# A change to a kernel

A Trainium2 kernel in Tile. Each change is traced through the code before it is run; then its result is given, and at the end why.

## The inputs

From the reference program:

~~~python
D_MODEL = 1024
BATCH = 1
SEQ = 2048
DEPTH = 1
CHUNK = 64
Q_BLOCK = 128
EPS = 1e-6
NEG = -1e30
A_HEADS = 6
A_NOPE = 64
A_ROPE = 32
A_V = 64
A_Q_RANK = 384
A_KV_RANK = 256
A_WIDTH = A_HEADS * A_V
ROPE_THETA = 10000.0
B_HEADS = 5
B_HD = 64
B_WIDTH = B_HEADS * B_HD
B_LEFT_CHUNKS = 8
B_BAND = (B_LEFT_CHUNKS + 1) * CHUNK
REL_CLIP = 128
C_HEADS = 5
C_HD = 64
C_WIDTH = C_HEADS * C_HD
FORGET_BIAS_INIT = 2.0
D_MIX = A_WIDTH + B_WIDTH + C_WIDTH
IN_SIZES = (A_Q_RANK, A_KV_RANK, A_ROPE, A_WIDTH,
            B_WIDTH, B_WIDTH, B_WIDTH, B_WIDTH,
            C_WIDTH, C_WIDTH, C_WIDTH, C_HEADS, C_WIDTH)
N_IN = (A_Q_RANK + A_KV_RANK + A_ROPE + A_WIDTH + 4 * B_WIDTH + 4 * C_WIDTH + C_HEADS)
kernel_name = "hybrid_mla_chunkband_fox_encoder"
_drawn_inputs = setup_inputs
def setup_inputs(seed: int = 0) -> dict:
    key = jax.random.key(seed)
    ks = jax.random.split(key, 16)
    f32 = jnp.float32
    x = jax.random.normal(ks[0], (BATCH, SEQ, D_MODEL), f32)
    c = jax.random.normal(ks[1], (BATCH, D_MODEL), f32)
    start = jax.random.randint(ks[2], (BATCH, 1), 0, 64, dtype=jnp.int32) * CHUNK
    positions = (start + jnp.arange(SEQ, dtype=jnp.int32)[None, :]).astype(jnp.int32)
    w_ada = jax.random.normal(ks[3], (DEPTH, D_MODEL, 3 * D_MODEL), f32) * D_MODEL ** -0.5
    b_ada = jax.random.normal(ks[4], (DEPTH, 3 * D_MODEL), f32) * 0.02
    norm_g = 1.0 + 0.02 * jax.random.normal(ks[5], (DEPTH, D_MODEL), f32)
    w_in = jax.random.normal(ks[6], (DEPTH, D_MODEL, N_IN), f32) * D_MODEL ** -0.5
    a_q_norm_g = 1.0 + 0.02 * jax.random.normal(ks[7], (DEPTH, A_Q_RANK), f32)
    a_w_uq = jax.random.normal(ks[8], (DEPTH, A_Q_RANK, A_HEADS * (A_NOPE + A_ROPE)), f32) * A_Q_RANK ** -0.5
    a_kv_norm_g = 1.0 + 0.02 * jax.random.normal(ks[9], (DEPTH, A_KV_RANK), f32)
    a_w_ukv = jax.random.normal(ks[10], (DEPTH, A_KV_RANK, A_HEADS * (A_NOPE + A_V)), f32) * A_KV_RANK ** -0.5
    b_rel_bias = 0.2 * jax.random.normal(ks[11], (DEPTH, B_HEADS, 2 * REL_CLIP + 1), f32)
    c_forget_b = FORGET_BIAS_INIT + 0.1 * jax.random.normal(ks[12], (DEPTH, C_HEADS), f32)
    w_out = jax.random.normal(ks[13], (DEPTH, D_MIX, D_MODEL), f32) * D_MIX ** -0.5
    final_g = 1.0 + 0.02 * jax.random.normal(ks[14], (D_MODEL,), f32)
    return {"x": x, "c": c, "positions": positions, "w_ada": w_ada, "b_ada": b_ada,
            "norm_g": norm_g, "w_in": w_in, "a_q_norm_g": a_q_norm_g, "a_w_uq": a_w_uq,
            "a_kv_norm_g": a_kv_norm_g, "a_w_ukv": a_w_ukv, "b_rel_bias": b_rel_bias,
            "c_forget_b": c_forget_b, "w_out": w_out, "final_g": final_g}
def setup_inputs(seed=0):
    import zlib
    import numpy as np
    out = dict(_drawn_inputs(seed))
    spreads = {}
    factors = {'b_ada': 3.2,
     'norm_g': 5.762,
     'a_q_norm_g': 8.0,
     'a_kv_norm_g': 8.0,
     'b_rel_bias': 7.492,
     'c_forget_b': 5.321,
     'final_g': 2.899}
    for name, (base, spread) in spreads.items():
        noise = np.random.default_rng([zlib.crc32(name.encode()), seed]).standard_normal(out[name].shape)
        drawn = base * np.exp(spread * noise) if base else spread * noise
        out[name] = __import__('jax').numpy.asarray(drawn.astype(out[name].dtype))
    for name, factor in factors.items():
        out[name] = (out[name] * factor).astype(out[name].dtype)
    return out
~~~

## The kernel

This version passes the check below. Parts that the changes do not touch are left out, as marked.

~~~python
import math
from contextlib import ExitStack
import concourse.bass as bass
import concourse.tile as tile
from concourse import mybir
from concourse._compat import with_exitstack
F32 = mybir.dt.float32
F32R = mybir.dt.float32r
BF16 = mybir.dt.bfloat16
I32 = mybir.dt.int32
AF = mybir.ActivationFunctionType
ALU = mybir.AluOpType
# ... lines 13 to 16 left out
D = 1024
NT = S // 128
HT = 1024
# ... lines 20 to 25 left out
O_BQ, O_BK, O_BV, O_BG = 1056, 1376, 1696, 2016
O_CQQ, O_CK, O_CV, O_CF, O_CG = 2336, 2656, 2976, 3296, 3301
def _groups():
    g = [("L0", list(range(0, 384))), ("L1", list(range(384, 672)))]
    g.append(("VB", list(range(O_BV, O_BV + 320))))
    g.append(("VC", list(range(O_CV, O_CV + 326))))
    for h in range(BH):
        g.append((f"QB{h}", list(range(O_BQ + 64 * h, O_BQ + 64 * h + 64)) + list(range(O_BK + 64 * h, O_BK + 64 * h + 64))))
    for h in range(CH):
        g.append((f"QC{h}", list(range(O_CQQ + 64 * h, O_CQQ + 64 * h + 64)) + list(range(O_CK + 64 * h, O_CK + 64 * h + 64))))
    for i in range(3):
        g.append((f"GA{i}", list(range(O_AG + 128 * i, O_AG + 128 * i + 128))))
    gates = list(range(O_BG, O_BG + 320)) + list(range(O_CG, O_CG + 320))
    for i in range(5):
        g.append((f"G{i}", gates[128 * i:128 * i + 128]))
# ... lines 41 to 49 left out
def kernel_body(ctx: ExitStack, tc: tile.TileContext, a: dict, out: bass.AP):
    nc = tc.nc
    V, A, G, T = nc.vector, nc.scalar, nc.gpsimd, nc.tensor
    dma = nc.sync.dma_start
    const = ctx.enter_context(tc.tile_pool(name="const", bufs=1))
    small = ctx.enter_context(tc.tile_pool(name="small", bufs=4))
    big = ctx.enter_context(tc.tile_pool(name="big", bufs=1))
# ... lines 57 to 59 left out
    def pst(tag, bufs=2):
        return ps.tile([128, 512], F32, tag=tag, name=tag, bufs=bufs)
    def opool(name, bufs=2, side="left"):
# ... lines 63 to 67 left out
    def load_const(name, shape, dt=F32):
        t = const.tile(shape, dt, name="c_" + name)
        dma(out=t, in_=a[name])
# ... lines 71 to 84 left out
    def rotary(pool):
# ... lines 86 to 92 left out
        for e in (9, 21):
            q = math.floor(rest * 2.0 ** e) / 2.0 ** e
            parts.append(q)
            rest -= q
        parts.append(rest)
# ... lines 98 to 104 left out
        V.tensor_tensor(nl, n, nh, op=ALU.subtract)
# ... lines 106 to 114 left out
        V.tensor_tensor(cr, cr, red, op=ALU.add)
        for src, dst in ((red, sin_t), (cr, cos_t)):
            V.tensor_scalar(src, src, PI, -PI, op0=ALU.min, op1=ALU.max)
            A.activation(dst, src, AF.Sin)
    th = const.tile([128, 8], F32, name="th0")
    A.activation(th, c_sb, AF.Tanh, scale=0.5)
    V.scalar_tensor_tensor(th, in0=th, scalar=1.0, in1=c_sb, op0=ALU.add, op1=ALU.mult)
    V.tensor_scalar(cact, th, 0.5, 0.0, op0=ALU.mult, op1=ALU.add)
    def rsqrt(v, n, nm, r=None):
        y = col(nm + "y", n)
        G.tensor_tensor(y, v, mhalf[:, 0:n], op=ALU.pow)
        t = col(nm + "t", n)
        G.tensor_tensor(t, y, y, op=ALU.mult)
        G.tensor_tensor(t, t, v, op=ALU.mult)
        G.tensor_scalar(t, t, -0.5, 1.5, op0=ALU.mult, op1=ALU.add)
        r = col(nm + "r", n) if r is None else r
        G.tensor_tensor(r, y, t, op=ALU.mult)
        return r
    def evac_split(dst_hi, dst_lo, src, scale=None):
        if scale is None:
            A.activation(dst_hi, src, AF.Copy)
            V.tensor_tensor(dst_lo, src, dst_hi.bitcast(F32), op=ALU.subtract)
        else:
            A.activation(dst_hi, src, AF.Copy, scale=scale)
            V.scalar_tensor_tensor(dst_lo, in0=src, scalar=scale, in1=dst_hi.bitcast(F32), op0=ALU.mult, op1=ALU.subtract)
    def load_x(i, xt):
        dma(out=xt, in_=a["x"][128 * i:128 * i + 128, :])
        return xt
    def x_norm(xt, sq, r):
        ss, vv = col("xss"), col("xvv")
        A.activation(sq, xt, AF.Square, accum_out=ss)
        G.tensor_scalar(vv, ss, 1.0 / D, EPS, op0=ALU.mult, op1=ALU.add)
        rsqrt(vv, 1, "xr", r)
    def h_units(hT, x_of, xn_of, tmp_of, ptag, norms=None):
        pairs = []
        for p2 in range(4):
            xns = []
            def norm(j, p2=p2, xns=xns):
# ... lines 153 to 160 left out
                xns.append(xn)
            def turn(k, p2=p2, xns=xns, box={}):
# ... lines 163 to 169 left out
                A.activation(tmp, tp, AF.Identity, scale=sc1[:, k:k + 1], bias=shf[:, k:k + 1])
# ... lines 171 to 173 left out
                (V, G)[k % 2].tensor_tensor(h[:, 1, k, 256 * p2:256 * p2 + 256], tmp, hi.bitcast(F32), op=ALU.subtract)
            pairs.append([lambda j=j, f=norm: f(j) for j in range(2)] + [lambda k=k, f=turn: f(k) for k in range(8)])
# ... lines 176 to 185 left out
    with opool("ada", 2, "right") as pool:
        mod = pst("mx")
        for c in range(2):
            acc = pool.tile([128, D], F32, tag="acc", name="acc")
            if c == 1:
# ... lines 191 to 193 left out
                dma(out=posi, in_=a["positions"])
                dma(out=inv, in_=a["inv_freq"].to_broadcast([128, 16]))
                rotary(pool)
            for k in range(8):
                wa = pool.tile([128, D], F32, tag="wa", name="wa", bufs=8)
                dma(out=wa, in_=a["w_ada"][128 * k:128 * k + 128, D * c:D * c + D])
# ... lines 200 to 209 left out
        V.scalar_tensor_tensor(sc1, in0=sc1, scalar=1.0, in1=ng, op0=ALU.add, op1=ALU.mult)
# ... lines 211 to 217 left out
    V.tensor_scalar(mt, tri, 1.0, BIG, op0=ALU.subtract, op1=ALU.mult)
    sel = const.tile([128, 4, 128], F32R, name="sel")
    raw = wr()
    dma(out=raw[:, 0:512], in_=a["sel"])
    V.tensor_copy(sel.rearrange("p j t -> p (j t)"), raw[:, 0:512])
    mpads = [const.tile([128, 128], F32R, name=f"mpad{i}") for i in range(2)]
    for t in mpads:
        G.memset(t.bitcast(F32), 0.0)
    def late_constants():
        tp = pst("mx")
        T.transpose(tp[:, 0:128], tri, ident)
        V.tensor_scalar(mtt, tp[:, 0:128], 1.0, BIG, op0=ALU.subtract, op1=ALU.mult)
    fbias = const.tile([128, CH], F32, name="fbias")
    dma(out=fbias, in_=a["c_forget_b"].to_broadcast([128, CH]))
    norms = const.tile([128, 8], F32, name="norms")
    latg = const.tile([128, 5], F32, name="latg")
    dma(out=latg[:, 0:3], in_=a["a_q_norm_g"])
    dma(out=latg[:, 3:5], in_=a["a_kv_norm_g"])
# ... lines 236 to 238 left out
    d_k = {(g, h, b): dr.tile([128, 512], F32R, name=f"dk{g}{h}{b}")
           for g, n, bs in (("B", BH, (1,)), ("C", CH, (0, 1))) for h in range(n) for b in bs}
# ... lines 241 to 249 left out
    def small_loads():
        for n in ("ek_a", "eq_a", "ek_b", "eq_b", "ek_c", "eq_c"):
            ext[n] = dr.tile(list(a[n].shape), F32R, name="d_" + n)
            dma(out=ext[n].bitcast(F32), in_=a[n])
        for h in range(BH):
            dma(out=d_e[h], in_=a["rel_e"][h:h + 1, :].to_broadcast([128, 384]))
            dma(out=d_er[h], in_=a["rel_er"][h:h + 1, :].to_broadcast([128, 384]))
    def dcopy(out, in_):
        dma(out=out.bitcast(F32), in_=in_.bitcast(F32))
    carry = const.tile([128, CH], F32, name="carry")
    V.memset(carry, 0.0)
    def gate_row(pool):
        box = {}
        def part(k):
            wa = wr()
            dma(out=wa, in_=a["w_ada"][128 * k:128 * k + 128, 2048:3072])
# ... lines 266 to 275 left out
    def gate_sum(pool, acc):
        bg = pool.tile([1, D], F32, tag="xn", name="bg", bufs=3)
        dma(out=bg, in_=a["b_gate"])
# ... lines 279 to 282 left out
        V.tensor_scalar(bg, bg, 0.5, 0.0, op0=ALU.mult, op1=ALU.add)
        dma(out=d_gate, in_=bg)
    def load_w(pool, grp, nm, bufs, eng):
# ... lines 286 to 288 left out
        for c in range(0, 8 * n, 1024):
            m = min(1024, 8 * n - c)
            raw = wr()
            dma(out=raw[:, 0:m], in_=a["w_in"][:, o + c:o + c + m])
            A.activation(hi[:, c:c + m], raw[:, 0:m], AF.Copy)
            eng.tensor_tensor(lo[:, c:c + m], raw[:, 0:m], hi[:, c:c + m].bitcast(F32), op=ALU.subtract)
        return [t.rearrange("p (k n) -> p k n", k=8) for t in (hi, lo)]
    def mm3_units(dst, terms):
        n = len(terms)
        def one(i):
            lh, ll, rh, rl = terms[i]
            T.matmul(dst, lhsT=lh, rhs=rh, start=i == 0, stop=False)
            T.matmul(dst, lhsT=lh, rhs=rl, start=False, stop=False)
            T.matmul(dst, lhsT=ll, rhs=rh, start=False, stop=i == n - 1)
        return [lambda i=i: one(i) for i in range(n)]
    def mm3(dst, terms):
        for u in mm3_units(dst, terms):
# ... lines 306 to 328 left out
    def store_v(pool, p, heads, first_parity, dst, t):
        vt = pool.tile([128, 6, 128], F32R, tag="vst", name="vst", bufs=2)
        src = p[:, 0:64 * heads].rearrange("p (h d) -> p h d", d=64)
        for par in range(2):
            s0 = (par + first_parity) % 2
            hs = src[:, s0::2, :]
            hi = vt[:, s0:heads:2, 64 * par:64 * par + 64]
            lo = vt[:, s0:heads:2, 64 - 64 * par:128 - 64 * par]
            evac_split(hi, lo, hs)
        dcopy(dst[:, :, t, :].rearrange("h p d -> p h d"), vt[:, 0:heads, :])
    class Spread:
        def __init__(self, units):
            self.units, self.at = units, 0
        def upto(self, share):
            n = len(self.units) if share >= 1 else int(len(self.units) * max(share, 0.0))
            while self.at < n:
                self.units[self.at]()
                self.at += 1
    def stage_lv(half, hT, wt_pool, h_pairs, h_done, first):
        wt = {}
        wt["L0"] = load_w(wt_pool, "L0", "wb", 1, V)
        with opool("lat", 1, "right") as lpool:
# ... lines 351 to 358 left out
            with opool("tmp", 2, "right") as pool:
                rest = latents(half, hT, wt, wt_pool, pool, lath, latl, h_pairs)
            h_done()
            with opool("upw", 1) as pool:
                return values(half, hT, wt, wt_pool, pool, lath, latl, rest, first)
    def latents(half, hT, wt, wt_pool, pool, lath, latl, h_pairs):
# ... lines 365 to 372 left out
        def norm(t, s, n):
            zl, ss = zls[t], ssq[t]
            vv = col("lvv")
            G.tensor_scalar(vv, ss[:, s:s + 1], 1.0 / n, EPS, op0=ALU.mult, op1=ALU.add)
# ... lines 377 to 385 left out
        def lat_kv(t):
# ... lines 387 to 391 left out
            ci, si = cos_t[:, half * 8 + t, :], sin_t[:, half * 8 + t, :]
# ... lines 393 to 398 left out
            V.tensor_tensor(kper[:, 0:16], t1[:, 0, :], t1[:, 1, :], op=ALU.subtract)
# ... lines 400 to 406 left out
        def turn_kpe(b):
# ... lines 408 to 412 left out
            V.tensor_tensor(kp[32:64, :], tp[0:32, :], kp[0:32, :].bitcast(F32), op=ALU.subtract)
            dcopy(d_kpe[half * 2 + b].rearrange("c r t -> (c r) t"), kp)
# ... lines 415 to 420 left out
        def run(steps, other=()):
            o = Spread(list(other))
            for i, u in enumerate(steps):
                u()
                o.upto((i + 1) / len(steps))
# ... lines 426 to 436 left out
        if half == 0:
            late_constants()
        run(turns(1))
    def forget_gate(half, work):
        box = {}
        fl, neg, ab, n, pe, s1, fw = [work[:, 40 * i:40 * i + 40] for i in range(7)]
        sums, fr = work[:, 0:80], work[:, 280:440]
        def chain():
# ... lines 445 to 458 left out
            V.tensor_scalar(ni.bitcast(I32), n, 127.0, -8388608.0, op0=ALU.subtract, op1=ALU.mult)
# ... lines 460 to 470 left out
            V.scalar_tensor_tensor(box["lf"], in0=q, scalar=-2.0, in1=neg, op0=ALU.mult, op1=ALU.subtract)
        def add_up():
# ... lines 473 to 485 left out
            V.tensor_tensor(frv[:, :, :, 1], f8, frf[:, :, :, 0], op=ALU.subtract)
            V.tensor_scalar(frv[:, :, :, 2], frf[:, :, :, 0], -1.0, 0.0, op0=ALU.mult, op1=ALU.add)
            V.tensor_scalar(frv[:, :, :, 3], frf[:, :, :, 1], -1.0, 0.0, op0=ALU.mult, op1=ALU.add)
        def rows(b, pool):
# ... lines 490 to 494 left out
            dcopy(d_f[half * 2 + b], frow)
        return fl, chain, add_up, rows
    def values(half, hT, wt, wt_pool, pool, lath, latl, rest, first):
        wt["VB"] = load_w(wt_pool, "VB", "wb", 1, V)
        fl, chain, add_up, rows = forget_gate(half, pool.tile([128, 440], F32, name="work", bufs=1))
        def val_c(t):
            p = proj_tok(hT, wt["VC"], t, 326)
            V.tensor_tensor(fl[:, 5 * t:5 * t + 5], p[:, 320:325], fbias, op=ALU.add)
            store_v(pool, p, 5, 1, d_vc[half * 2 + t // 4], t % 4)
        def val_b(t):
            p = proj_tok(hT, wt["VB"], t, 320)
            store_v(pool, p, 5, 0, d_vb[half * 2 + t // 4], t % 4)
        def wsplit(src, shape, nm):
# ... lines 508 to 512 left out
            for c in range(0, n, 1024):
                m = min(1024, n - c)
                raw = wr()
                dma(out=raw[:, 0:m], in_=src[:, c:c + m])
                A.activation(hi[:, c:c + m], raw[:, 0:m], AF.Copy)
                G.tensor_tensor(lo[:, c:c + m], raw[:, 0:m], hi[:, c:c + m].bitcast(F32), op=ALU.subtract)
# ... lines 519 to 533 left out
        w_first = load_w(wt_pool, first, "wb", 1, V)
        qst = wt_pool.tile([128, 6, 512], F32R, tag="wahi", name="qst", bufs=1)
        qps = wt_pool.tile([128, 2304], F32, tag="walo", name="qps", bufs=1)
        box = {"st": 0}
# ... lines 538 to 540 left out
        for b in range(2):
            gb = half * 2 + b
            bs = slice(512 * b, 512 * b + 512)
            def positionless(i, w, ks, dst):
# ... lines 545 to 549 left out
                for e in range(2):
                    dcopy(dst[2 * i + e, gb][:, 0:64, :].rearrange("c r t -> r c t"), st[64 * e:64 * e + 64])
            qpt = [qps[:, 192 * t:192 * t + 192] for t in range(4)]
            def rotate(t):
# ... lines 554 to 566 left out
                G.tensor_tensor(qp[:, :, 0, :], tt[:, 0], tt[:, 1], op=ALU.subtract)
                G.tensor_tensor(qp[:, :, 1, :], tt[:, 2], tt[:, 3], op=ALU.add)
# ... lines 569 to 581 left out
            qk = [lambda i=i, w=w, ks=ks, dst=dst: positionless(i, w, ks, dst) for i in range(3)
                  for w, ks, dst in ((w_qn, range(3), d_qa), (w_kn, range(3, 5), d_ka))]
# ... lines 584 to 587 left out
        made = [{}, {}]
        for b in range(2):
            for u in proj_feat_units(hT, lambda: w_first, b, made[b]):
                u()
        return made
    def m_rows(box, pm_of, dst):
# ... lines 594 to 597 left out
        def put():
            tp = pst("mx")
            T.transpose(tp[:, 0:128], box["mp"].bitcast(F32), ident)
            V.tensor_tensor(dst()[96:128, :].rearrange("p (j t) -> p j t", j=4),
# ... lines 602 to 604 left out
    def body_units(pool, kind, tb, par, scale, qk, V_of, sg_of, dst):
        if kind == "B":
            js = [j for j in range(max(0, 4 * tb - 4), 4 * tb + 4)]
            full = 4 * tb - 1 if tb else 0
            js.remove(full)
            js = [full] + js
        else:
            js = list(range(4 * tb + 4))
        box = {}
        o0, o1 = 64 * par, 64 * par + 64
        i0, i1 = 64 - o0, 128 - o0
        def scores(n):
            j = js[n]
            d = j - 4 * tb
            if d >= 0:
                v0, v1 = 128 * d, 512
            elif kind == "B":
                v0, v1 = 0, 128 * (d + 5)
            else:
                v0, v1 = 0, 512
            c0, c1 = v0, v1
            st = pst("st", 3)
            qk(st, j, c0, c1)
            p32 = pool.tile([128, 512], F32, tag="acc" if n == 0 else "p32", name="p32", bufs=2 if n == 0 else 4)
            ph = pool.tile([128, 512], F32R, tag="ph", name="ph", bufs=PB)
            A.activation(ph[:, v0:v1], st[:, v0:v1], AF.Exp, scale=scale)
            A.activation(p32[:, v0:v1], st[:, v0:v1], AF.Exp, scale=scale)
            A.activation(st[:, v0:v1], st[:, v0:v1], AF.Exp, scale=scale)
            box[n] = (st, p32, ph, c0, c1)
        def parts(n):
            st, p32, ph, c0, c1 = box[n]
            pl = pool.tile([128, 512], F32R, tag="pl", name="pl", bufs=PB)
            V.tensor_tensor(pl[:, c0:c1], st[:, c0:c1], ph[:, c0:c1].bitcast(F32), op=ALU.subtract)
            if n == 0:
                box["acc"] = p32
            else:
                acc = box["acc"]
                G.tensor_tensor(acc[:, c0:c1], acc[:, c0:c1], p32[:, c0:c1], op=ALU.add)
            box[n] = (ph, pl, c0, c1)
        def values(n):
            if n == 0:
                box["pv"] = pst("pv", 1)
            pv = box["pv"]
            ph, pl, c0, c1 = box.pop(n)
            vt = V_of(js[n])
            T.matmul(pv[:, c0:c1], lhsT=vt, rhs=ph[:, c0:c1], start=n == 0, stop=False)
            T.matmul(pv[:, c0:c1], lhsT=vt, rhs=pl[:, c0:c1], start=False, stop=n == len(js) - 1)
        def end():
            pv = box["pv"]
            ob = pool.tile([128, 512], F32, tag="oo", name="ob", bufs=2)
            A.activation(ob, pv, AF.Copy)
# ... lines 656 to 662 stand in the diff
            tp = pst("mx")
            s4 = pool.tile([128, 4], F32, tag="s4", name="s4")
            for t in range(4):
                T.transpose(tp[:, 128 * t:128 * t + 128], acc[:, 128 * t:128 * t + 128], ident)
            V.reduce_sum(s4, tp.rearrange("p (j k) -> p j k", j=4), axis=AX.X)
            rs = box["rs"] = pool.tile([128, 4], F32, tag="rs", name="rs")
            V.reciprocal(rs, s4)
        def gate():
# ... lines 671 to 679 stand in the diff
        return pool.tile([128, 512], F32R, tag=tag, name=tag, bufs=bufs)
    def load_v(pool, src, h):
        vt = pool.tile([128, 4, 128], F32R, tag="v", name="v", bufs=KB)
        dcopy(vt, src[h])
        return vt
    class Tiles:
        def __init__(self, pool, names):
            self.pool, self.names, self.w = pool, names, {}
            self.ahead(0)
        def ahead(self, n):
            if n < len(self.names) and self.names[n] not in self.w:
                self.w[self.names[n]] = load_w(self.pool, self.names[n], "w", 2, G if n > 1 else V)
        def get(self, name):
            return self.w[name]
        def used(self, name):
            self.ahead(self.names.index(name) + 1)
    def gate_units(pool, hT, grp, half, pend, key, tiles):
        units = [lambda: tiles.used(grp)]
        for b in (2 * half, 2 * half + 1):
            pb = {}
            units += proj_feat_units(hT, lambda: tiles.get(grp), b - 2 * half, pb)
            def fin(b=b, pb=pb):
                sg = pool.tile([128, 512], F32, tag="sg", name="sg", bufs=4)
                A.activation(sg, pb["p"], AF.Tanh, scale=0.5)
                V.scalar_tensor_tensor(sg, in0=sg, scalar=1.0, in1=pb["p"], op0=ALU.add, op1=ALU.mult)
                pend[key, b] = sg
            units.append(fin)
        return units
    class BCHead:
        def __init__(self, pool, half, hT, hp, pend, tiles):
            self.pool, self.half, self.hT, self.pend, self.tiles = pool, half, hT, pend, tiles
            self.kind, self.h = ("B", hp) if hp < 5 else ("C", hp - 5)
            self.pair, self.par = hp // 2, hp % 2
            self.blocks = [2 * half, 2 * half + 1]
            self.old = [] if half == 0 else ([1] if self.kind == "B" else [0, 1])
            self.kb, self.qb, self.vb = {}, {}, {}
            self.c8 = None
        def ext_k(self, b, k1):
            if self.kind == "B":
                dcopy(k1[64:128, :], ext["ek_b"][:, 512 * b:512 * b + 512])
            else:
                dcopy(k1[64:128, :], ext["ek_c"][:, :])
                dcopy(k1[66:68, :], d_f[b][4 * self.h + 2:4 * self.h + 4, :])
        def load_old(self):
            pool = self.pool
            for b in self.old:
                k1, k2 = slot(pool, "k1", KB), slot(pool, "k2", KB)
                src = d_k[self.kind, self.h, b]
                dcopy(k1[0:64, :], src[64:128, :])
                dcopy(k2, src)
                self.ext_k(b, k1)
                self.kb[b] = (k1, k2)
                self.vb[b] = load_v(pool, (d_vb if self.kind == "B" else d_vc)[b], self.h)
        def bias_load(self):
            pool, h = self.pool, self.h
            te = pool.tile([128, 256], F32, tag="te", name="te", bufs=1)
            dma(out=te, in_=bass.AP(tensor=d_e.tensor, offset=d_e[h].offset + 127, ap=[[383, 128], [1, 256]]))
            tb32 = pool.tile([128, 640], F32, tag="tb32", name="tb32", bufs=2)
            dma(out=tb32[:, 384:640], in_=bass.AP(tensor=d_er.tensor, offset=d_er[h].offset + 127, ap=[[383, 128], [1, 256]]))
            c8 = pool.tile([128, 1], F32, tag="c8", name="c8")
            dma(out=c8, in_=a["rel_er"][h:h + 1, 0:1].to_broadcast([128, 1]))
            self.tb32, self.c8, self.te = tb32, c8, te
        def bias(self):
            pool, te, tb32, c8 = self.pool, self.te, self.tb32, self.c8
            G.tensor_scalar(c8, c8, 8.0, 0.0, op0=ALU.mult, op1=ALU.add)
# ... lines 745 to 750 stand in the diff
            G.tensor_tensor(tel[:, 0:256], te, teh[:, 0:256].bitcast(F32), op=ALU.subtract)
            self.teh, self.tel = teh, tel
        def evac(self, b, p):
            pool = self.pool
            k1, k2 = slot(pool, "k1", KB), slot(pool, "k2", KB)
            q1, q2 = slot(pool, "q1", QB), slot(pool, "q2", QB)
            A.activation(q1[0:64, :], p[0:64, :], AF.Copy)
            A.activation(k1[0:64, :], p[64:128, :], AF.Copy)
            V.tensor_tensor(q2[64:128, :], p[0:64, :], q1[0:64, :].bitcast(F32), op=ALU.subtract)
            V.tensor_tensor(k2[0:64, :], p[64:128, :], k1[0:64, :].bitcast(F32), op=ALU.subtract)
            A.activation(k2[64:128, :], p[64:128, :], AF.Copy)
            A.activation(q2[0:64, :], p[0:64, :], AF.Copy)
            self.kb[b], self.qb[b] = (k1, k2), (q1, q2)
            if (self.kind, self.h, b) in d_k:
                dcopy(d_k[self.kind, self.h, b], k2)
            self.ext_k(b, k1)
            self.vb[b] = load_v(pool, (d_vb if self.kind == "B" else d_vc)[b], self.h)
            if self.kind == "B":
                dcopy(q1[64:96, :], ext["eq_b"][:, 512 * b:512 * b + 512])
            else:
                dcopy(q1[64:96, :], ext["eq_c"][:, :])
                dcopy(q1[64:66, :], d_f[b][4 * self.h:4 * self.h + 2, :])
        def fill(self, mid, made=None):
            grp = f"Q{self.kind}{self.h}"
# ... lines 775 to 790 stand in the diff
            nch = b + 1 if kind == "C" else (2 if b else 1)
            def piece(q, c):
                if "pm" not in box:
                    box["pm"] = pool.tile([128, 4, 4], F32, tag="pm", name="pm")
                pm = box["pm"]
                q1 = self.qb[b][0]
                lhs = q1[0:96, 128 * q:128 * q + 128]
                mx = pst("mx")
                if kind == "C":
                    n = 512 if c < b else 128 * (q + 1)
                    T.matmul(mx[:, 0:n], lhsT=lhs, rhs=kb[c][0][0:96, 0:n], start=True, stop=c < b)
                    if c == b:
                        T.matmul(mx[:, n - 128:n], lhsT=ident_b, rhs=mtt, start=False, stop=True)
                    V.reduce_max(pm[:, q, c:c + 1], mx[:, 0:n], axis=AX.X)
                    return
                if c == nch - 1:
                    kk, s, n = b, 0, 128 * (q + 1)
                    off = 640 - n
                else:
                    kk, s, n, off = b - 1, 128 * q, 128 * (4 - q), 0
                T.matmul(mx[:, 0:n], lhsT=lhs, rhs=kb[kk][0][0:96, s:s + n], start=True, stop=True)
                V.tensor_tensor_reduce(mx[:, 0:n], mx[:, 0:n], self.tb32[:, off:off + n], 1.0, -3e38,
                                       op0=ALU.add, op1=ALU.max, accum_out=pm[:, q, c:c + 1])
            return [lambda q=q, c=c: piece(q, c) for q in range(4) for c in range(nch)] + m_rows(
                box, lambda: box["pm"][:, :, 0:nch], lambda: self.qb[b][0])
        def qk(self, b, st, j, c0, c1):
            k1, k2 = self.kb[j // 4]
            q1, q2 = self.qb[b]
            ks = slice(128 * (j % 4), 128 * (j % 4) + 128)
            d = j - 4 * b
            T.matmul(st[:, c0:c1], lhsT=k2[:, ks], rhs=q2[:, c0:c1], start=True, stop=False)
            if self.kind == "C":
                if d >= 0:
                    T.matmul(st[:, 128 * d:128 * d + 128], lhsT=ident_b, rhs=mt, start=False, stop=False)
            elif d >= -1:
                r0, r1 = max(128 * d, 0), min(128 * d + 256, 512)
                s0 = r0 - 128 * d
                T.matmul(st[:, r0:r1], lhsT=ident_r, rhs=self.teh[:, s0:s0 + r1 - r0], start=False, stop=False)
                T.matmul(st[:, r0:r1], lhsT=ident_r, rhs=self.tel[:, s0:s0 + r1 - r0], start=False, stop=False)
            T.matmul(st[:, c0:c1], lhsT=k1[:, ks], rhs=q1[:, c0:c1], start=False, stop=True)
        def body(self, b):
            return body_units(self.pool, self.kind, b, self.par, 0.125,
                              lambda *x: self.qk(b, *x), lambda j: self.vb[j // 4][:, j % 4, :],
                              lambda: self.pend[self.pair, b], d_o[3 + self.pair, b])
    class AHead:
        kind = "A"
        def __init__(self, pool, half, hT, h, pend):
            self.pool, self.half, self.hT, self.h, self.pend = pool, half, hT, h, pend
            self.pair, self.par = h // 2, h % 2
            self.blocks = [2 * half, 2 * half + 1]
            self.kb, self.qb, self.vb = {}, {}, {}
        def load_kv(self, b):
            pool, h = self.pool, self.h
            k1, k2 = slot(pool, "k1", KB), slot(pool, "k2", KB)
            for c, k in ((0, k1), (1, k2)):
                dcopy(k[0:64, :], d_ka[h, b][c])
                dcopy(k[64:96, :], d_kpe[b][c])
            dcopy(k1[96:128, :], ext["ek_a"][:, 512 * b:512 * b + 512])
            self.kb[b] = (k1, k2)
            self.vb[b] = load_v(pool, d_va[b], h)
        def load_q(self, b):
            q1, q2 = slot(self.pool, "q1", QB), slot(self.pool, "q2", QB)
            for c, q in ((0, q1), (1, q2)):
                dcopy(q[0:96, :], d_qa[self.h, b][c])
            dcopy(q1[96:128, :], ext["eq_a"][:, 512 * b:512 * b + 512])
            self.qb[b] = (q1, q2)
        def fill(self, mid):
            units = [lambda b=b: self.load_kv(b) for b in range(2 * self.half + 1)]
            units.append(lambda: self.load_q(self.blocks[0]))
            units.append(lambda: self.load_kv(self.blocks[1]))
            units.append(lambda: self.load_q(self.blocks[1]))
            return units + mid
        def max_units(self, b):
            pool, box = self.pool, {}
            def piece(q, c):
                if "pm" not in box:
                    box["pm"] = pool.tile([128, 4, 4], F32, tag="pm", name="pm")
                n = 512 if c < b else 128 * (q + 1)
                mx = pst("mx")
                T.matmul(mx[:, 0:n], lhsT=self.qb[b][0][:, 128 * q:128 * q + 128], rhs=self.kb[c][0][:, 0:n], start=True, stop=True)
                V.reduce_max(box["pm"][:, q, c:c + 1], mx[:, 0:n], axis=AX.X)
            return [lambda q=q, c=c: piece(q, c) for q in range(4) for c in range(b + 1)] + m_rows(
                box, lambda: box["pm"][:, :, 0:b + 1], lambda: self.qb[b][1])
        def qk(self, b, st, j, c0, c1):
            k1, k2 = self.kb[j // 4]
            q1, q2 = self.qb[b]
            ks = slice(128 * (j % 4), 128 * (j % 4) + 128)
            T.matmul(st[:, c0:c1], lhsT=k2[0:96, ks], rhs=q1[0:96, c0:c1], start=True, stop=False)
            T.matmul(st[:, c0:c1], lhsT=k1[:, ks], rhs=q1[:, c0:c1], start=False, stop=False)
            T.matmul(st[:, c0:c1], lhsT=k1[:, ks], rhs=q2[:, c0:c1], start=False, stop=True)
        def body(self, b):
            return body_units(self.pool, "A", b, self.par, 96.0 ** -0.5,
                              lambda *x: self.qk(b, *x), lambda j: self.vb[j // 4][:, j % 4, :],
                              lambda: self.pend[("A", self.pair), b], d_o[self.pair, b])
    def load_wo(wo, k):
# ... lines 886 to 892 stand in the diff
            raw = wr()
            o32 = raw.rearrange("p (k t) -> p k t", k=8)
            for k in range(8):
                dma(out=o32[:, k, :], in_=d_o[k, b][:, 128 * t:128 * t + 128])
            oh = pool.tile([128, 1024], F32R, tag="whi", name="oh", bufs=2)
            ol = pool.tile([128, 1024], F32R, tag="wlo", name="ol", bufs=2)
            A.activation(oh, raw, AF.Copy)
            G.tensor_tensor(ol, raw, oh.bitcast(F32), op=ALU.subtract)
            xt = wr()
            dma(out=xt, in_=a["x"][128 * i:128 * i + 128, :])
            box.update(oh=oh.rearrange("p (k t) -> p k t", k=8), ol=ol.rearrange("p (k t) -> p k t", k=8), xt=xt)
        def run(c, k):
            if k == 0:
                box["p"] = pst("pj")
                sl = slice(512 * c, 512 * c + 512)
                box["u"] = mm3_units(box["p"], [(box["oh"][:, n, :], box["ol"][:, n, :], wo[:, 0, n, sl], wo[:, 1, n, sl]) for n in range(8)])
            box["u"][k]()
            if k == 7:
                sl = slice(512 * c, 512 * c + 512)
                y = pool.tile([128, 512], F32, tag="oo", name="y", bufs=2)
                V.tensor_tensor(y, box["p"], gate[c], op=ALU.mult)
                G.tensor_tensor(box["xt"][:, sl], y, box["xt"][:, sl], op=ALU.add)
        def end():
            xt = box["xt"]
            ss, vv = col("xss"), col("xvv")
# ... lines 918 to 934 stand in the diff
        def settle():
            if part:
                part.pop()()
            if len(behind) == LAG or behind and not todo[0]:
                values, end, t = behind.pop(0)
                values()
                if end:
                    end()
                    tail.extend((clock[0] + d, u) for d, u in zip((1, 3), t))
        def step(scores, share, maxima):
            settle()
            if scores:
                scores[0]()
                part.append(scores[1])
                behind.append(scores[2:])
                todo[0] -= 1
            while tail and tail[0][0] <= clock[0]:
                tail.pop(0)[1]()
            for spread, upto in zip((fill,) + maxima, share):
                spread.upto(upto)
            clock[0] += 1
        def tiles_of(body):
            units, end, t = body
            return [(*u[:2], u[2], end if n == len(units) - 1 else None, t) for n, u in enumerate(units)]
        todo = [10 ** 6]
        for n, head in enumerate(heads):
            nxt = heads[n + 1] if n + 1 < len(heads) else None
            fill = Spread(nxt.fill(mids.get(n, [])) if nxt else mids.get(n, []))
            b0, b1 = head.blocks
            m1 = Spread(head.max_units(b1))
            m2 = Spread(nxt.max_units(nxt.blocks[0])) if nxt else Spread([])
            u0, u1 = tiles_of(head.body(b0)), tiles_of(head.body(b1))
            n0, n1 = len(u0), len(u1)
            if not nxt:
# ... lines 969 to 975 stand in the diff
    hT = hT0
    for half in range(2):
        if half == 0:
            made = stage_lv(0, hT, wt_pool, [h0[0][2:]] + h0[1:], lambda: h0p.__exit__(None, None, None), "QB0")
            small_loads()
            wtp.__exit__(None, None, None)
        else:
            with opool("wt", 1) as wt_pool:
                made = stage_lv(1, hT, wt_pool, [], lambda: None, "QB0")
        KB = 4 + 2 * half
        with opool("xx") as pool:
            pend = {}
            for tag, n, bufs in (("sg", 512, 4), ("p32", 512, 4), ("k1", 512, KB), ("v", 512, KB), ("oo", 512, 2), ("q1", 512, QB),
                                 ("oa", 512, 2), ("ph", 512, PB), ("pl", 512, PB), ("k2", 512, KB), ("q2", 512, QB),
                                 ("whi", 1024, 2), ("wlo", 1024, 2)):
                pool.tile([128, n], F32 if tag in ("sg", "p32", "oo", "oa") else F32R, tag=tag, name=tag, bufs=bufs)
            if half == 0:
                order = ["B0", "B1", "A0", "A1", "B2", "B3", "A2", "A3", "B4", "C0", "C1", "C2", "C3", "C4", "A4", "A5"]
# ... lines 994 to 1000 stand in the diff
                    names.append("Q" + order[n + 1])
                if n in mid:
                    names.append(mid[n])
            tiles = Tiles(pool, names)
            def gates(grp):
                key = ("A", int(grp[2])) if grp[1] == "A" else int(grp[1])
                return gate_units(pool, hT, grp, half, pend, key, tiles)
            heads = [AHead(pool, half, hT, int(o[1]), pend) if o[0] == "A" else
                     BCHead(pool, half, hT, int(o[1]) + (5 if o[0] == "C" else 0), pend, tiles) for o in order]
            mids = {n: gates(g) for n, g in mid.items()}
            if half == 0:
                mids[3] = mids.get(3, []) + gate_row(pool)
                mids[7] = mids.get(7, []) + [lambda t=t: x_norm(load_x(8 + t, wr()), pool.tile([128, D], F32, tag="xn", name="sq", bufs=3),
                                              norms[:, t:t + 1]) for t in range(8)]
                nxt = []
                def next_h():
                    if not nxt:
                        nxt.append(big.tile([128, 2, 8, HT], F32R, tag="big", name="hT"))
                    return nxt[0]
                h1 = h_units(next_h, lambda t: load_x(8 + t, wr()), lambda: pool.tile([128, D], F32, tag="xn", name="xn", bufs=3),
                             lambda k: pool.tile([128, 256], F32, tag=("teh", "tel")[k % 2], name="htmp", bufs=2), "pj", norms)
                h1 = sum(h1, [])
                mids[13], mids[14], mids[15] = h1[:16], h1[16:32], h1[32:]
            else:
                box, fg, gate = {}, [], []
                def get_rows():
                    for src, dst in ((a["final_g"], fg), (d_gate, gate)):
                        for c, tag in enumerate(("teh", "tel")):
                            t = pool.tile([128, 512], F32, tag=tag, name="row", bufs=2)
                            dma(out=t, in_=src[:, 512 * c:512 * c + 512].to_broadcast([128, 512]))
# ... lines 1031 to 1046 stand in the diff
    import numpy as np
    c = {}
    c["ident"] = np.eye(128, dtype=np.float32)
    k = np.arange(128)
    c["tri"] = (k[:, None] <= k[None, :]).astype(np.float32)
    m = np.zeros((128, 512), np.float32)
    for t in range(4):
        for base in (0, 64, 96):
            m[base + t, 128 * t:128 * t + 128] = 1.0
    c["sel"] = m
    c["inv_freq"] = (10000.0 ** (-np.arange(0, 32, 2) / 32)).astype(np.float32)[None, :]
    t = np.arange(S)
    tl, odd = t // 128, (t // 64) % 2
    ek = np.zeros((32, S), np.float32)
    eq = np.zeros((32, S), np.float32)
    ek[0:8] = 1.0
    for i in range(16):
        ek[8 + i] = np.where((tl == i) & (odd == 1), -BIG, 0.0)
        eq[8 + i] = np.where((tl == i) & (odd == 0), 1.0, 0.0)
    c["ek_a"], c["eq_a"] = ek, eq
    ek = np.zeros((64, S), np.float32)
    eq = np.zeros((32, S), np.float32)
    for i in range(16):
        ek[i] = np.where((tl == i) & (odd == 1), -BIG, 0.0)
        eq[i] = np.where((tl == i) & (odd == 0), 1.0, 0.0)
        ek[16 + i] = np.where((tl == i - 4) & (odd == 0), -BIG, 0.0)
        eq[16 + i] = np.where((tl == i) & (odd == 1), 1.0, 0.0)
    ek[32:40] = 1.0
    c["ek_b"], c["eq_b"] = ek, eq
    ek = np.zeros((64, 512), np.float32)
    eq = np.zeros((32, 512), np.float32)
    ek[0:2] = 1.0
    ek[32:40] = 1.0
    eq[2:4] = 1.0
    c["ek_c"], c["eq_c"] = ek, eq
    return c
def _layout(i):
    import numpy as np
    def kp(w):
        return w.reshape(-1, 128, w.shape[-1]).transpose(1, 0, 2)
    r = {}
    r["x"] = i["x"][0]
    r["c"] = i["c"][0].reshape(8, 128).T
    r["positions"] = i["positions"][0].reshape(NT, 128).T
    r["w_ada"] = i["w_ada"][0]
    r["b_ada"] = i["b_ada"][0].reshape(24, 128).T
    r["b_gate"] = i["b_ada"][:, 2048:]
    r["norm_g"] = i["norm_g"][0].reshape(8, 128).T
    r["a_q_norm_g"] = i["a_q_norm_g"][0].reshape(3, 128).T
    r["a_kv_norm_g"] = i["a_kv_norm_g"][0].reshape(2, 128).T
# ... lines 1097 to 1111 left out
def kernel(**inputs):
# ... lines 1113 to 1119 left out
    aps = {n: nc.dram_tensor("in_" + n, v.shape, mybir.dt.from_np(v.dtype), kind="ExternalInput").ap()
           for n, v in arrays.items()}
    o = nc.dram_tensor("out_0", (S, D), F32, kind="ExternalOutput").ap()
# ... lines 1123 to 1126 left out
~~~

## The check

Each version is built for the chip and then run in the instruction-level simulator with its race detector on. The run must end, and the outputs must be finite and agree with the reference within bounds. A version can fail by a data race, a semaphore race, a deadlock, NaN or inf, wrong values, a read of memory that it has not written, or a refusal by the build. The simulator fills memory that was never written with NaN and refuses most reads of bytes that still belong to an earlier tile. Tile gives a tile its slot at its first write; tiles of one tag take their slots in the order in which the code first writes them, while other ready work may be reordered; a deadlock over slots is found when the kernel is built. The race detector takes semaphore waits and drains, with what follows from them, as order. Queue order serves between TensorE's matmuls and transposes, except in the row-tile case below; on another engine it does not order a compute instruction's write after an earlier compute instruction's read, whatever the distance. It also counts as data races, when nothing orders them, two engines on one PSUM bank and 32-partition quadrant, reads included; two matmuls from different row tiles of one tiling mode into one bank and quadrant; and two Pool instructions in which different Q7 cores both read or both write the same 16 partitions, the cores being counted from each operand's start partition. A wait on an engine's compute instruction covers its earlier compute instructions. Most reads of SBUF or PSUM bytes last written under another tensor's name are refused, padding included.

## Change 1, to the kernel above

~~~diff
--- before.py
+++ after.py
@@ -656,7 +656,6 @@
             oa = pool.tile([128, 512], F32, tag="oa", name="oa", bufs=2)
             A.activation(oa[o0:o1, :], ob[i0:i1, :], AF.Copy)
             G.tensor_tensor(oa[o0:o1, :], oa[o0:o1, :], ob[o0:o1, :], op=ALU.add)
-            G.tensor_tensor(oa[o0:o1, :], oa[o0:o1, :], sg_of()[o0:o1, :], op=ALU.mult)
             box["oa"] = oa
         def sums():
             acc = box["acc"]
@@ -671,9 +670,10 @@
             rb = pst("mx")
             for t in range(4):
                 T.transpose(rb[:, 128 * t:128 * t + 128], box["rs"][:, t:t + 1].to_broadcast([128, 128]), ident)
-            oo = pool.tile([128, 512], F32, tag="oo", name="oo", bufs=2)
-            V.tensor_tensor(oo[o0:o1, :], rb[o0:o1, :], box["oa"][o0:o1, :], op=ALU.mult)
-            dma(out=dst[o0:o1, :], in_=oo[o0:o1, :])
+            gr, oa = pool.tile([128, 512], F32, tag="oo", name="gr", bufs=2), box["oa"]
+            V.tensor_tensor(gr[o0:o1, :], rb[o0:o1, :], sg_of()[o0:o1, :], op=ALU.mult)
+            G.tensor_tensor(oa[o0:o1, :], oa[o0:o1, :], gr[o0:o1, :], op=ALU.mult)
+            dma(out=dst[o0:o1, :], in_=oa[o0:o1, :])
         return [(lambda n=n: scores(n), lambda n=n: parts(n), lambda n=n: values(n)) for n in range(len(js))], end, [sums, gate]
     QB, PB, LAG = 3, 3, 3
     def slot(pool, tag, bufs):
@@ -745,6 +745,8 @@
             G.memset(tb32[:, 0:384], 0.0)
             G.tensor_scalar(tb32[:, 384:640], tb32[:, 384:640], 8.0, c8, op0=ALU.mult, op1=ALU.subtract)
             G.tensor_scalar(te, te, 8.0, c8, op0=ALU.mult, op1=ALU.subtract)
+        def bias_split(self):
+            pool, te = self.pool, self.te
             teh = pool.tile([128, 512], F32R, tag="teh", name="teh", bufs=2)
             tel = pool.tile([128, 512], F32R, tag="tel", name="tel", bufs=2)
             A.activation(teh[:, 0:256], te, AF.Copy)
@@ -775,16 +777,20 @@
             units = [] if made else [lambda: self.tiles.used(grp)]
             if self.kind == "B":
                 units.append(self.bias_load)
+                if made:
+                    units.append(self.bias)
             for n, b in enumerate(self.blocks):
                 pb = made[n] if made else {}
                 if not made:
                     units += proj_feat_units(self.hT, lambda: self.tiles.get(grp), b - 2 * self.half, pb)
-                if n == 0 and self.kind == "B":
+                if n == 0 and self.kind == "B" and not made:
                     units.append(self.bias)
                 units.append(lambda b=b, pb=pb: self.evac(b, pb["p"]))
                 if n == 0:
                     units.append(self.load_old)
                     units += mid
+            if self.kind == "B":
+                units.insert(len(units) if made else -3, self.bias_split)
             return units
         def max_units(self, b):
             kb, kind, pool, box = self.kb, self.kind, self.pool, {}
@@ -886,7 +892,7 @@
         raw = wr()
         dma(out=raw, in_=a["w_out"][128 * k:128 * k + 128, :])
         A.activation(wo[:, 0, k, :], raw, AF.Copy)
-        (V, G)[k % 2].tensor_tensor(wo[:, 1, k, :], raw, wo[:, 0, k, :].bitcast(F32), op=ALU.subtract)
+        G.tensor_tensor(wo[:, 1, k, :], raw, wo[:, 0, k, :].bitcast(F32), op=ALU.subtract)
     def out_units(pool, wo, gate, fg, i):
         b, t, box = i // 4, i % 4, {}
         def begin():
@@ -918,17 +924,17 @@
             A.activation(box["oh"].rearrange("p k t -> p (k t)"), xt, AF.Square, accum_out=ss)
             G.tensor_scalar(vv, ss, 1.0 / D, EPS, op0=ALU.mult, op1=ALU.add)
             r = rsqrt(vv, 1, "xr")
-            if i < 8:
+            if i < 12:
                 A.activation(xt, xt, AF.Copy, scale=r)
             for c in range(2):
                 sl = slice(512 * c, 512 * c + 512)
-                if i < 8:
+                if i < 12:
                     G.tensor_tensor(xt[:, sl], xt[:, sl], fg[c], op=ALU.mult)
                 else:
                     V.scalar_tensor_tensor(xt[:, sl], in0=xt[:, sl], scalar=r, in1=fg[c], op0=ALU.mult, op1=ALU.mult)
             dma(out=out[128 * i:128 * i + 128, :], in_=xt)
         return [begin] + [lambda c=c, k=k: run(c, k) for c in range(2) for k in range(8)] + [end]
-    def attention(heads, made, first, mids):
+    def attention(heads, made, first, mids, last):
         Spread(heads[0].fill([], made) + first).upto(1)
         Spread(heads[0].max_units(heads[0].blocks[0])).upto(1)
         tail, clock, behind, part = [], [0], [], []
@@ -969,7 +975,10 @@
                 todo[0] = n0 + n1
             for i, u in enumerate(u0):
                 step(u, (((i + 1) / (n0 + n1)) ** 0.8, (i + 1) / (n0 - 1)), (m1,))
+            late = Spread([] if nxt else last)
             for i, u in enumerate(u1):
+                if not nxt:
+                    late.upto((i - 8) / (n1 - 9))
                 step(u, (((n0 + i + 1) / (n0 + n1)) ** 0.8, (i + 1 - 0.4 * n1) / (0.6 * n1 - 1) if i + 1 < n1 else 1), (m2,))
         while behind or tail:
             step(None, (), ())
@@ -994,7 +1003,7 @@
                 mid = {1: "GA0", 2: "G1", 5: "GA1", 6: "G2", 9: "G3", 11: "G4", 12: "GA2"}
             else:
                 order = ["B0", "B1", "B2", "B3", "B4", "C0", "C1", "C2", "C3", "C4", "A0", "A1", "A2", "A3", "A4", "A5"]
-                mid = {1: "G1", 3: "G2", 5: "G3", 7: "G4", 9: "GA0", 10: "GA1", 13: "GA2"}
+                mid = {1: "G1", 3: "G2", 5: "G3", 7: "G4", 9: "GA0", 10: "GA1", 12: "GA2"}
             names = ["G0"]
             for n in range(16):
                 if n < 15 and order[n + 1][0] != "A":
@@ -1031,16 +1040,17 @@
                             dst.append(t)
                 def get_wo():
                     box["wo"] = big.tile([128, 2, 8, D], F32R, tag="big", name="wo")
-                mids[12] = mids.get(12, []) + [get_rows, get_wo] + [lambda k=k: load_wo(box["wo"], k) for k in range(8)]
+                mids[12] = mids.get(12, []) + [get_rows, get_wo] + [lambda k=k: load_wo(box["wo"], k) for k in range(4)]
+                mids[13] = [lambda k=k: load_wo(box["wo"], k) for k in range(4, 8)]
                 def outs(i):
                     return [lambda: box.update({i: out_units(pool, box["wo"], gate, fg, i)})] + [lambda j=j: box[i][j]() for j in range(18)]
-                for n, r in ((14, range(4)), (15, range(4, 8))):
+                for n, r in ((13, range(2)), (14, range(2, 6)), (15, range(6, 8))):
                     mids[n] = mids.get(n, []) + [u for i in r for u in outs(i)]
-            attention(heads, made, gates("G0"), mids)
+            attention(heads, made, gates("G0"), mids, [u for i in range(8, 12) for u in outs(i)] if half else [])
             if half == 0:
                 hT = nxt[0]
             else:
-                for i in range(8, 16):
+                for i in range(12, 16):
                     for u in outs(i):
                         u()
 def _constants():
~~~

### Trace

1. The hunks in diff order.
 - `end`: drops the Pool multiply of `oa` by `sg`.
 - `gate`: V writes `gr` (tag "oo", 2 slots) from PSUM `rb` and `sg`. Pool multiplies `oa` by `gr`, and the DMA now reads `oa` (tag "oa", 2 slots).
 - `bias`: cut in two. `bias_split` writes `teh` and `tel` (2 slots each) from `te` (1 slot).
 - `fill`: places `bias` and `bias_split`.
 - `load_wo`: the low part is always made on Pool.
 - `out_units`: the test `i < 8` becomes `i < 12`.
 - `attention`: new argument `last`, run as `late` in the last head's second block.
 - Half 1: GA2 moves from 13 to 12, the `load_wo` calls split over 12 and 13, outs start at 13, and tiles 8 to 11 go to `last`.

2. `gate` operands. `rb` is the one PSUM input of the V instruction, `sg` is in SBUF, and `gr` is F32 in SBUF. All start at `o0`, which is 0 or 64. Pool reads only SBUF (`oa`, `gr`), as the Trainium skill's PSUM page requires of GpSimd. Rows `o0:o1` of `gr` are written by V just before. Rows `o0:o1` of `oa` are written by the A copy and the Pool add in `end`. The DMA reads only those rows, so no unwritten byte is touched. The value is (ob halves)·(rb·sg), the same product as before in another order.

3. Pool cores. Does the new multiply at start partition 64 meet a Pool access by other cores? On `oa`, the add and the multiply both start at `o0`, so each row has the same core in both. The "oo" slots are also read from partition 0, as `y`, in `V.tensor_tensor(y, ...)` followed by the Pool add. Between a Pool read of one "oo" tile and a Pool read of the next tile in the same slot, A or V writes the slot after waiting for its release. Those two Pool reads of one slot are therefore ordered; Pool pairs on different slots or tensors are not covered by this.

4. `oa` and "oo" slots. An `oa` lives from `end` to its DMA. `tail.extend((clock[0] + d, u) ... (1, 3))` puts `gate` three clocks after `end`. The shortest block has 4 score tiles, so successive ends are 4 clocks apart and at most two `oa` are live. Each "oo" tile (`ob`, `gr`, `y`) is written and consumed within one unit, and no consumer waits for a later "oo" tile.

5. `sg` lifetime, now read in `gate`. There are 4 slots and 2 tiles per group. The last values of a block come at step 2 of the next one (LAG = 3), so `gate` comes at step 5.
 - Half 0, head 2: G1 needs the G0 slots. A1's fill has 4 load units, then the gate units; with about 8 projection units per block, the first `fin` is near unit 14 of 23, or about step 7 of 12. It needs only the b0 slot, read a block earlier; the second `fin` comes later still.
 - Half 0, head 12: GA2 needs the G3 slots. The mids come after about 11 units, so the first `fin` is near step 5 and again takes the b0 slot. The second is well after step 5.
 - Half 1, head 12: GA2 takes the GA0 slots. Head 11's last gate is at step 5 of 28, and the first `fin` is near step 12.
 The exact projection unit count is in left-out lines, but the old readers precede the second `fin` by a wide margin. A V reader also depends on transposes of `rs`, not on the new `sg`.

6. `bias_split`. With `made`, the units are bias_load, bias, evac, load_old, evac, bias_split. Bias still follows its loads, and the split follows bias. Without `made`, `units.insert(-3, ...)` lands before the last three units, of which evac of b1 is the last; bias stands before evac of b0, so the split is after it. Who needs `teh` first? `qk`, in the new head's scores. The fill reaches share 1 on the last step of the preceding head, so the split is written before that. Early `m2` maxima use `tb32` alone, which `bias` completes. `te` has one slot, and the next `bias_load` belongs to a later head, after this split. `teh` has two slots for the old and new heads.

7. Half 1 order. `names` still gets GA0, GA1, GA2 in the same sequence, so `Tiles.ahead` is unchanged. `mids[12]` begins with GA2's projections, then `get_rows` and `get_wo`. The `wo` tile takes the single "big" slot after the last reader of `hT` in code order. Key 13 is no longer in `mid`, so `mids[13] = [...]` overwrites nothing. Its loads of `wo` k = 4..7 precede outs 0 and 1. Outs 0 to 7 read `d_o[k, 0]` and `d_o[k, 1]`, written in half 0.

8. `late`: is `d_o[k, 2]` stored before tile 8 reads it? Head A5 in half 1 has n0 = 12, n1 = 16. At u1 steps 0, 1, 2 `settle` pops u0's last three tiles; step 2 runs `end`, and `gate` comes at step 5 with the DMA. `late.upto((i - 8) / 7)` gives a negative share clamped to 0 up to i = 7, 0 at i = 8, 1/7 of 76 units at i = 9, and all at i = 15. The first `begin` is emitted four steps after the store, and Tile orders DRAM tile accesses. The other k come from earlier heads. In half 0, n1 = 8, so the divisor is -1 over an empty list: no division by zero.

9. Two output streams interleave in head 15: the fill (outs 6, 7) and `late` (8 to 11). Each holds one `oh`, one `ol`, one `xt` and at most one "pj" bank. whi, wlo and pj have two slots, which suffices because a stream's next `begin` or k = 0 comes after its previous reader. The count for `wr` is left out; two live `xt` need two slots, and `raw` is released before its stream's `xt` needs its place. Each "pj" tile is its own bank, so one stream's `start=True` cannot clear the other's written bits, the zero region being one bank by the Trainium skill's PSUM page. `box` is separate per `out_units` call.

10. The remainder. `A.activation(xt, xt, AF.Copy, scale=r)` for i in 8..11 is the form used for i < 8. The Pool subtract for `wo` is the form used for odd k. `outs` is evaluated only when `half` is 1, where it is defined. Tiles 12 to 15 run after the drain loop has stored block 3.

11. No fault was found. The riskiest new access is the `late` read of `d_o[2, 2]`; A5's gate at step 5, against a first `begin` at i = 9, closes it. The remaining risk lies in the unseen `wr` count and in slots with two streams. The forecast is that the version passes.

Verdict before the run: it passes the check (chance of passing: 85 in 100).

### Result

The version passed the check.

## Why change 1 passed

A near version produced NaN or inf:

~~~text
NonfiniteError: do22_354 has 8192 nan elements, 50%
~~~

From that version to this one:

~~~diff
--- before.py
+++ after.py
@@ -979,5 +979,5 @@
             for i, u in enumerate(u1):
                 if not nxt:
-                    late.upto((i - 3) / (n1 - 4))
+                    late.upto((i - 8) / (n1 - 9))
                 step(u, (((n0 + i + 1) / (n0 + n1)) ** 0.8, (i + 1 - 0.4 * n1) / (0.6 * n1 - 1) if i + 1 < n1 else 1), (m2,))
         while behind or tail:
~~~

The tightest place is the first read of `d_o[2, 2]` by `late`. In the last head (A5, n0 = 12, n1 = 16), u0's last tile is popped at u1 step 2, where `end` runs. Its tail entry `clock[0] + 3` puts `gate`, whose `dma(out=dst[o0:o1, :], in_=oa[o0:o1, :])` stores the block, at step 5. `late.upto((i - 8) / (n1 - 9))` emits nothing through i = 8, and int(76/7) = 10 units at i = 9, before that step, so the store comes four steps earlier in code order.

The near version used `(i - 3) / (n1 - 4)`. At i = 4 that is int(76/12) = 6 units, so `begin` of tile 8 is traced before the store at step 5. The deciding rule rests on the code: a read traced before a write has no dependency on it. The message fits. A 128 by 128 read is 16384 elements, and 8192, or 50%, are the 64 rows that A5 (par 1) had not yet stored; A4 (par 0) had stored the others. That `do22_354` is `d_o[2, 2]` is likely, since its naming line is left out.

On a chip. No chip run of this version is shown, and a pass in the simulator leaves that open.

The trace in hindsight. Step 8 decided it: `gate` at step 5 of u1 against a first `begin` at i = 9, with zero, 1/7 and all of 76 units at i = 8, 9 and 15. These recount correctly. Step 5 rested on a guess of about 8 projection units per block, and step 9 on the unseen count of `wr` buffers. The pass settles both for the build and the simulator: no slot deadlock came from two output streams or from GA2's earlier place.

To carry over. When output work that reads a DRAM tile is interleaved into the loop that still produces that tile, count the loop step at which the delayed store is emitted and the first step at which the fractional schedule releases a reader; the store must be emitted first.
